# A change to a kernel

A Trainium2 kernel in raw Bass. Each change is traced through the code before it is run; then its result is given, and at the end why.

## The inputs

From the reference program:

~~~python
D_MODEL = 1024
BATCH = 1
SEQ = 2048
DEPTH = 1
CHUNK = 64
EPS = 1e-6
GDN_HEADS = 4
GDN_DK = 128
GDN_DV = 128
GDN_QK_W = GDN_HEADS * GDN_DK
GDN_V_W = GDN_HEADS * GDN_DV
CONV_WIDTH = 4
CONV_CH = 2 * GDN_QK_W + GDN_V_W
ATTN_Q_HEADS = 8
ATTN_KV_HEADS = 2
ATTN_GROUP = ATTN_Q_HEADS // ATTN_KV_HEADS
ATTN_HEAD_DIM = 64
ATTN_Q_W = ATTN_Q_HEADS * ATTN_HEAD_DIM
ATTN_KV_W = ATTN_KV_HEADS * ATTN_HEAD_DIM
WINDOW = 128
WINDOW_CHUNKS = WINDOW // CHUNK
MIX_W = GDN_V_W + ATTN_Q_W
D_FF = 4 * D_MODEL
IN_SIZES = [GDN_QK_W, GDN_QK_W, GDN_V_W, GDN_V_W, GDN_HEADS, GDN_HEADS, ATTN_Q_W, ATTN_KV_W, ATTN_KV_W]
IN_COLS = sum(IN_SIZES)
IN_SPLITS = [sum(IN_SIZES[:i + 1]) for i in range(len(IN_SIZES) - 1)]
kernel_name = 'hybrid_gdn_swa_streaming_block'
_drawn_inputs = setup_inputs
def setup_inputs(seed: int = 0) -> dict:
    key = jax.random.key(seed)
    ks = jax.random.split(key, 16)
    f32 = jnp.float32
    x = jax.random.normal(ks[0], (BATCH, SEQ, D_MODEL), f32)
    norm1_w = 1.0 + 0.02 * jax.random.normal(ks[1], (DEPTH, D_MODEL), f32)
    w_in = jax.random.normal(ks[2], (DEPTH, D_MODEL, IN_COLS), f32) * D_MODEL ** -0.5
    conv_w = jax.random.normal(ks[3], (DEPTH, CONV_WIDTH, CONV_CH), f32) * CONV_WIDTH ** -0.5
    a_log = jnp.log(jax.random.uniform(ks[4], (DEPTH, GDN_HEADS), f32, minval=1.0, maxval=16.0))
    dt = jnp.exp(jax.random.uniform(ks[5], (DEPTH, GDN_HEADS), f32,
                                    minval=float(np.log(1e-3)), maxval=float(np.log(1e-1))))
    dt_bias = dt + jnp.log(-jnp.expm1(-dt))
    gdn_norm_w = 1.0 + 0.02 * jax.random.normal(ks[6], (DEPTH, GDN_DV), f32)
    q_norm_w = 1.0 + 0.02 * jax.random.normal(ks[7], (DEPTH, ATTN_HEAD_DIM), f32)
    k_norm_w = 1.0 + 0.02 * jax.random.normal(ks[8], (DEPTH, ATTN_HEAD_DIM), f32)
    sinks = 0.5 * jax.random.normal(ks[9], (DEPTH, ATTN_Q_HEADS), f32)
    w_out = jax.random.normal(ks[10], (DEPTH, MIX_W, D_MODEL), f32) * MIX_W ** -0.5
    norm2_w = 1.0 + 0.02 * jax.random.normal(ks[11], (DEPTH, D_MODEL), f32)
    w1 = jax.random.normal(ks[12], (DEPTH, D_MODEL, D_FF), f32) * D_MODEL ** -0.5
    w2 = jax.random.normal(ks[13], (DEPTH, D_FF, D_MODEL), f32) * D_FF ** -0.5
    return {'x': x, 'norm1_w': norm1_w, 'w_in': w_in, 'conv_w': conv_w, 'a_log': a_log,
            'dt_bias': dt_bias, 'gdn_norm_w': gdn_norm_w, 'q_norm_w': q_norm_w,
            'k_norm_w': k_norm_w, 'sinks': sinks, 'w_out': w_out, 'norm2_w': norm2_w,
            'w1': w1, 'w2': w2}
def setup_inputs(seed=0):
    import zlib
    import numpy as np
    out = dict(_drawn_inputs(seed))
    spreads = {}
    factors = {'norm1_w': 3.592,
     'gdn_norm_w': 6.614,
     'q_norm_w': 8.0,
     'k_norm_w': 8.0,
     'sinks': 6.464,
     'norm2_w': 10.592}
    for name, (base, spread) in spreads.items():
        noise = np.random.default_rng([zlib.crc32(name.encode()), seed]).standard_normal(out[name].shape)
        drawn = base * np.exp(spread * noise) if base else spread * noise
        out[name] = __import__('jax').numpy.asarray(drawn.astype(out[name].dtype))
    for name, factor in factors.items():
        out[name] = (out[name] * factor).astype(out[name].dtype)
    return out
~~~

## The kernel

This version passes the check below. Parts that the changes do not touch are left out, as marked.

~~~python
import math
from contextlib import ExitStack
import numpy as np
import concourse.bass as bass
from concourse import mybir
F32 = mybir.dt.float32
F32R = mybir.dt.float32r
ALU = mybir.AluOpType
ACT = mybir.ActivationFunctionType
AX = mybir.AxisListType
P = 128
D = 1024
SEQ = 2048
TOK = 512
GROUPS = SEQ // TOK
TILES = TOK // P
KT = D // P
HEADS = 4
PAIRS = 4
HD = 64
KEYS = 192
# ... lines 22 to 24 left out
CONV, GATE = 12, 4
U_BA, U_AV, U_AK, U_AQ = 16, 17, 18, 19
U_PAD, U_OUT, U_MLP = 23, 24, 32
UNITS = 96
# ... lines 29 to 31 left out
C_N1, C_N2, C_CONV, C_GN, C_QN, C_KN, C_ALOG, C_DT, C_SINK = 0, 8, 16, 64, 65, 66, 67, 68, 69
N_PAR = C_SINK + 2 * PAIRS
K_ID, K_ONE, K_MEAN, K_MEANX, K_HALF, K_CAUS, K_M0, K_LEV, K_SEL = 0, 1, 2, 3, 4, 5, 6, 7, 10
N_CONST = K_SEL + 2 * HEADS
class Signal:
    def __init__(self, sem, per_group, credit=0, step=1):
        self.sem, self.per_group, self.credit, self.step = sem, per_group, credit, step
    def after(self, g, n):
        return g * (self.per_group * self.step) + n * self.step + self.credit
def build(nc, x, w, par, con, bias, out):
    with ExitStack() as ctx:
        def sb(name, shape, dt=F32, scope=ctx):
            return scope.enter_context(nc.sbuf_tensor(name, shape, dt))
        def signal(name, per_group, credit=0, step=1):
            return Signal(ctx.enter_context(nc.semaphore(name)), per_group, credit, step)
        stage = sb("stage", [P, SLOTS, KT, P])
        w_h = sb("w_h", [P, 2, KT, P], F32R)
        w_l = sb("w_l", [P, 2, KT, P], F32R)
        xs = sb("xs", [P, KT, TOK])
# ... lines 51 to 58 left out
        tail = sb("tail", [P, CONV, 3])
        row = sb("row", [64, TOK])
        cst = sb("cst", [P, N_CONST, P])
        bia = sb("bia", [P, 2, PAIRS, 2, KEYS])
        prm = sb("prm", [P, N_PAR])
        nalog = sb("nalog", [P, 1])
# ... lines 65 to 71 stand in the diff
        qkvz = sb("qkvz", [P, 16, TOK])
        with ExitStack() as s:
            raw = sb("raw", [P, 2, 3 + TOK], F32, s)
            cy = sb("cy", [P, 2, TOK], F32, s)
            nq = sb("nq", [P, 2, TOK], F32, s)
# ... lines 77 to 79 left out
            rw = sb("rw", [P, 4, TOK], F32, s)
        eg = sb("eg", [P, 2, HEADS, P])
        d1 = sb("d1", [P, 2, HEADS, P])
        dt_ = sb("dt", [P, 2, HEADS, P])
# ... lines 84 to 86 left out
        kb = sb("kb", [P, 2, HEADS, P])
# ... lines 88 to 98 left out
        ps = ctx.enter_context(nc.psum_tensor("ps", [P, 8, 512], F32))
        SC0, PT, OV, NS, A0 = 0, 2, 3, 4, 6
        def ring(a, k):
            return 4 + 2 * a + k % 2
# ... lines 103 to 108 stand in the diff
        MAX, NMAX, SUM, SDIF, SEXP, RDEN = (slice(2 * i, 2 * i + 2) for i in range(6))
        def first_half(m, l):
            return m.rearrange("p (n two b) -> p n two b", two=2, b=2 << l)[:, :, 0, :]
        def flat(m):
# ... lines 113 to 119 stand in the diff
        w_hi = signal("w_hi", UNITS)
        w_lo = signal("w_lo", UNITS, credit=SLOTS)
        unit_done = signal("unit_done", UNITS, credit=2)
        x_loaded = signal("x_loaded", 1, step=16)
        next_loaded = [signal(f"next_loaded{i}", 1, step=16) for i in range(XPARTS)]
        y_stored = signal("y_stored", KT, step=16)
        N1, N2 = ({n: signal(f"{n}{i}", c) for n, c in
# ... lines 127 to 129 left out
        raw_ready = signal("raw_ready", 3 * CONV, credit=6)
        tap_done = signal("tap_done", 4 * CONV)
        silu_done = signal("silu_done", CONV, credit=2)
        z_ready = signal("z_ready", GATE)
        copied = signal("copied", 6)
        nsq_ready = signal("nsq_ready", NORMS)
        nsum_done = signal("nsum_done", NORMS)
# ... lines 137 to 151 stand in the diff
        y_ready = signal("y_ready", TILES * LEVELS)
        t_ready = signal("t_ready", TILES * LEVELS)
        x_ready = signal("x_ready", TILES * LEVELS)
        s_ready = signal("s_ready", TILES * HEADS)
        A = {n: signal(n, TILES * PAIRS) for n in
# ... lines 157 to 159 left out
        alo = signal("alo", TILES)
        pads = signal("pads", 1)
        res = signal("res", KT + 2 * KT, credit=1)
        fb_ready = signal("fb_ready", 32, credit=2)
# ... lines 164 to 166 left out
        block = ctx.enter_context(nc.Block())
        @block.sync
# ... lines 169 to 177 stand in the diff
                        sp.wait_ge(w_lo.sem, w_lo.after(g, i * SLOTS + (s + 1 - SLOTS)))
                        load(i * SLOTS + s, s)
            sp.wait_ge(w_lo.sem, w_lo.after(GROUPS, 1 - SLOTS))
            load(0, 0)
        @block.gpsimd
        def _(pool):
            def load_next(g):
                for i in range(XPARTS):
# ... lines 186 to 193 stand in the diff
                    pool.wait_ge(B["eg_r"].sem, B["eg_r"].after(g, t + 1))
                    nc.gpsimd.tensor_tensor(q_tile, q_tile, eg[:, t % 2], ALU.mult).then_inc(B["qd_r"].sem, 1)
                pool.wait_ge(unit_done.sem, unit_done.after(g, U_MLP + 32 + 16))
                pool.nop(nofuse=True)
                load_next((g + 1) % GROUPS)
                for m in range(KT):
                    pool.wait_ge(res.sem, res.after(g, 2 * KT + m + 1))
                    pool.nop(nofuse=True)
# ... lines 202 to 209 stand in the diff
        def _(act):
            def split_hi(g, u, n=0):
                s, b = n % SLOTS, n % 2
                act.wait_ge(w_loaded[s].sem, w_loaded[s].after(g, u_div(u, n) + 1))
                act.wait_ge(unit_done.sem, unit_done.after(g, u + (n - 1)))
                act.copy(w_h[:, b], stage[:, s]).then_inc(w_hi.sem, 1)
# ... lines 216 to 219 left out
            def root(N, g):
                act.wait_ge(N["mean_done"].sem, N["mean_done"].after(g, 1))
                act.activation(rt[:], ps[:, OV, :], ACT.Ln, bias=eps[:, 0:1]).then_inc(N["rt_ln"].sem, 1)
                act.wait_ge(N["rt_ln"].sem, N["rt_ln"].after(g, 1))
                act.activation(rt[:], rt[:], ACT.Exp, scale=-0.5).then_inc(N["rt_ready"].sem, 1)
            def n1_square(g, k):
                part = next_loaded[k // (KT // XPARTS)]
                act.wait_ge(part.sem, part.after(g, 1))
                square(N1, g, k, x_next[:, k])
# ... lines 229 to 235 stand in the diff
            act.sem_inc(raw_ready.sem, 6)
            act.sem_inc(silu_done.sem, 2)
            split_hi(0, 0)
            for k in range(KT):
                n1_square(0, k)
            root(N1, 0)
            for k in range(KT):
# ... lines 243 to 266 stand in the diff
                def norm_root(n):
                    act.wait_ge(nsum_done.sem, nsum_done.after(g, n + 1))
                    act.activation(rr[:, n % 2], ps[:, NS + n % 2, :], ACT.Ln, bias=eps[:, 0:1]).then_inc(nln_done.sem, 1)
                    act.wait_ge(nln_done.sem, nln_done.after(g, n + 1))
# ... lines 271 to 291 stand in the diff
                act.wait_ge(vt_ready.sem, vt_ready.after(g, 1))
                act.wait_ge(vt_sum.sem, vt_sum.after(g, 1))
                act.copy(vt[:, 1:], heads(OV)).then_inc(vt_ready.sem, 1)
                for j in range(PAIRS):
# ... lines 296 to 301 stand in the diff
                def exps(n):
                    b = n % 2
# ... lines 304 to 310 left out
                    act.activation(att[:, b, SEXP], att[:, b, SDIF], ACT.Exp).then_inc(A["es_r"].sem, 1)
# ... lines 312 to 314 left out
                for q in range(TILES // 2):
                    def tick(k):
                        if 0 <= k - 2 < 2 * PAIRS:
                            pt_copy(q * 2 * PAIRS + k - 2)
                        if k < 2 * PAIRS:
                            exps(q * 2 * PAIRS + k)
                    def att_out(a):
                        t = 2 * q + a
                        act.wait_ge(p_ov.sem, p_ov.after(g, t + 1))
# ... lines 324 to 339 stand in the diff
                    tick(1)
                    for l in range(LEVELS + 1):
                        for a in range(2):
                            if l:
                                n = q * 2 * LEVELS + 2 * (l - 1) + a
                                act.wait_ge(p_x.sem, p_x.after(g, n + 1))
                                act.copy(xi[:, a], heads(ring(a, 3 * l + 1))).then_inc(x_ready.sem, 1)
# ... lines 347 to 362 left out
                        act.activation(dt_[:, a], heads(PT), ACT.Ln, bias=eps[:, 0:1]).then_inc(B["oln"].sem, 1)
# ... lines 364 to 418 left out
        def _(dve):
            def own(sig, g, n):
                dve.wait_ge(sig.sem, sig.after(g, n))
# ... lines 422 to 432 left out
            def n1_norm(g, k):
                if k >= 2:
                    own(N1["h_ready"], g, k - 1)
                dve.scalar_tensor_tensor(out=ht[:, k % 2], in0=x_next[:, k], scalar=prm[:, C_N1 + k:C_N1 + k + 1],
                                         in1=rt[:], op0=ALU.mult, op1=ALU.mult).then_inc(ht_ready.sem, 1)
            def n1_low(g, k):
                dve.wait_ge(N1["hh_ready"].sem, N1["hh_ready"].after(g, k + 1))
                dve.tensor_tensor(h_l[:, k], ht[:, k % 2], h_h[:, k].bitcast(F32), ALU.subtract).then_inc(N1["h_ready"].sem, 1)
            dve.memset(eps[:], EPS).then_inc(init_done, 1)
            dve.memset(state[:], 0.0)
            dve.memset(tail[:], 0.0)
# ... lines 444 to 450 stand in the diff
            dve.wait_ge(init_done, 2)
            dve.sem_inc(w_lo.sem, SLOTS)
            dve.sem_inc(res.sem, 1)
            dve.sem_inc(fb_ready.sem, 2)
# ... lines 455 to 458 left out
            dve.wait_ge(N1["rt_ready"].sem, N1["rt_ready"].after(0, 1))
# ... lines 460 to 464 left out
            with dve.Fori(0, GROUPS) as g:
# ... lines 466 to 488 left out
                def norm_apply(n):
                    dve.wait_ge(nrr_ready.sem, nrr_ready.after(g, n + 1))
                    dst = kn[:, HD:] if n == 8 else src(n)
                    scale = (float(P) ** -0.5 if n < 4 else 1.0 if n < 8 else
                             prm[:, C_KN:C_KN + 1] if n == 8 else prm[:, C_QN:C_QN + 1])
                    if n == 8:
                        dve.tensor_copy(kn[:, 0:HD], kn[:, TOK:]).then_inc(normed.sem, 1)
                        own(normed, g, 9)
                    dve.scalar_tensor_tensor(out=dst, in0=src(n), scalar=scale, in1=rr[:, n % 2],
                                             op0=ALU.mult, op1=ALU.mult).then_inc(normed.sem, 1)
                rd = [0]
                def row_step(ins):
# ... lines 501 to 515 stand in the diff
                norm_apply(1)
# ... lines 517 to 548 stand in the diff
                def scores(n):
# ... lines 550 to 555 stand in the diff
                    dve.tensor_reduce(att[:, b, MAX], ss[:, b], AX.X, ALU.max).then_inc(A["amax"].sem, 1)
                    own(A["amax"], g, n + 1)
                    sink = nsink[:, 2 * j:2 * j + 2]
                    dve.scalar_tensor_tensor(out=att[:, b, NMAX], in0=att[:, b, MAX], scalar=-1.0,
                                             in1=sink, op0=ALU.mult, op1=ALU.min).then_inc(A["nmax"].sem, 1)
                    own(A["nmax"], g, n + 1)
                    dve.tensor_tensor(att[:, b, SDIF], att[:, b, NMAX], sink, ALU.subtract).then_inc(A["sdiff"].sem, 1)
# ... lines 563 to 572 left out
                for q in range(TILES // 2):
# ... lines 574 to 578 left out
                    def att_out(a):
                        t = 2 * q + a
                        tile = slice(t * P, t * P + P)
                        dve.wait_ge(ahi.sem, ahi.after(g, t + 1))
                        dve.tensor_tensor(h_l[:, 4:8, tile], heads(OV), h_h[:, 4:8, tile].bitcast(F32),
                                          ALU.subtract).then_inc(alo.sem, 1)
                    def w(s, a):
# ... lines 586 to 607 stand in the diff
                        dve.tensor_tensor(d1[:, a], heads(ring(a, 1)), dt_[:, a], ALU.mult).then_inc(B["db_r"].sem, 1)
                        w(B["db_r"], a)
                        w(B["p_gg"], a)
                        dve.tensor_tensor(at_[:, a], heads(ring(a, 0)), d1[:, a], ALU.mult).then_inc(B["at_r"].sem, 1)
                        w(B["at_r"], a)
                        dve.tensor_tensor(xi[:, a], at_[:, a], per_head(cst[:, K_M0, :]), ALU.mult).then_inc(B["x0a"].sem, 1)
                        w(B["x0a"], a)
                        dve.tensor_tensor(xi[:, a], xi[:, a], per_head(I), ALU.add).then_inc(B["x0"].sem, 1)
                    for a in range(2):
                        w(B["p_kq"], a)
                        dve.tensor_tensor(qk[:, a], heads(ring(a, 1)), dt_[:, a], ALU.mult).then_inc(B["qk_r"].sem, 1)
                    def key_value(a):
# ... lines 620 to 631 stand in the diff
                    for l in range(LEVELS):
                        for a in range(2):
                            n = q * 2 * LEVELS + 2 * l + a
                            dve.wait_ge(p_y.sem, p_y.after(g, n + 1))
                            dve.tensor_tensor(flat(d1[:, a])[:, 0:256].rearrange("p (h c) -> p h c", h=HEADS),
                                              ps[:, ring(a, 3 * l + (l == 0)), 0:256].rearrange("p (h c) -> p h c", h=HEADS),
                                              cst_lev(cst, l).unsqueeze(1).to_broadcast([P, HEADS, 64]),
                                              ALU.mult).then_inc(y_ready.sem, 1)
# ... lines 640 to 670 left out
                                          ALU.subtract).then_inc(B["mlo"].sem, 1)
# ... lines 672 to 688 left out
                                             op1=ALU.subtract).then_inc(N2["h_ready"].sem, 1)
# ... lines 690 to 725 left out
                for s in range(16):
# ... lines 727 to 730 left out
                    if s == 9:
                        dve.wait_ge(N1["rt_ready"].sem, N1["rt_ready"].after(g + 1, 1))
# ... lines 733 to 737 left out
        @block.tensor
# ... lines 739 to 758 stand in the diff
                pe.wait_ge(N["acc_ready"].sem, N["acc_ready"].after(g, KT))
# ... lines 760 to 771 stand in the diff
                    else:
                        pe.wait_ge(z_ready.sem, z_ready.after(g, m - 1))
                    unit(g, CONV, m, A0 + m % 2, hid)
                def norm_sum(n):
                    pe.wait_ge(nsq_ready.sem, nsq_ready.after(g, n + 1))
                    mm(ps[:, NS + n % 2, :], cst[:, K_ONE if n < 8 else K_HALF, :], nq[:, n % 2]).then_inc(nsum_done.sem, 1)
# ... lines 778 to 789 left out
                for t in range(TILES):
                    last = pe.transpose(heads(OV)[:, t], avr[:, t * P:t * P + P], I)
# ... lines 792 to 797 left out
                def sc(n):
# ... lines 799 to 801 left out
                    for e in range(2):
                        r = slice(HD * e, HD * e + HD)
                        last = mm(ps[:, SC0 + e, 0:KEYS], aq[r, j, t * P:t * P + P], kn[r, t * P:t * P + KEYS])
                    last.then_inc(A["p_sc"].sem, 1)
                def pt(n):
                    pe.wait_ge(A["p_ready"].sem, A["p_ready"].after(g, n + 1))
                    o = ps[:, PT, :].rearrange("p (e c k) -> p e c k", e=2, c=2)
                    for e in range(2):
                        for c in range(2):
                            last = pe.transpose(o[:, e, c], pp[:, n % 2, e, c * P:c * P + P], I)
                    last.then_inc(A["p_pt"].sem, 1)
                def ov(n):
# ... lines 814 to 819 left out
                    for e in range(2):
                        r = slice(HD * e, HD * e + HD)
                        for c in range(2):
                            last = mm(heads(OV)[r, j], vt[:, t + c, r], pts[:, n % 2, e, c], c == 0, c == 1)
# ... lines 824 to 827 left out
                for q in range(TILES // 2):
# ... lines 829 to 835 left out
                    def w(s, a):
                        pe.wait_ge(s.sem, s.after(g, 2 * q + a + 1))
                    def four(o, f, sig):
                        for h in range(HEADS):
                            last = f(o[:, h], h)
                        last.then_inc(sig.sem, 1)
# ... lines 842 to 854 stand in the diff
                        four(heads(ring(a, 0)), lambda o, h: mm(o, cst[0:64, K_SEL + 4 + h, :], row[0:64, (2 * q + a) * P:(2 * q + a + 1) * P]), B["p_gr"])
                        four(heads(ring(a, 1)), lambda o, h: mm(o, cst[0:64, K_SEL + h, :], row[0:64, (2 * q + a) * P:(2 * q + a + 1) * P]), B["p_br"])
                    def transposes(a):
                        four(heads(PT), lambda o, h: pe.transpose(o, part(1, a)[:, h], I), B["p_kt"])
                        four(heads(OV), lambda o, h: pe.transpose(o, part(2, a)[:, h], I), B["p_vt"])
# ... lines 860 to 866 stand in the diff
                        four(heads(ring(a, 1)), lambda o, h: mm(o, part(1, a)[:, h], part(0, a)[:, h]), B["p_kq"])
                    for a in range(2):
                        w(B["x0"], a)
                        four(heads(ring(a, 0)), lambda o, h: pe.transpose(o, xi[:, a, h], I), B["p_t0"])
# ... lines 871 to 901 left out
                    def values(a):
# ... lines 903 to 906 left out
                        for h in range(HEADS):
                            mm(o[:, h], xi[:, a, h], part(2, a)[:, h], True, False)
                            last = mm(o[:, h], ti[:, a, h], state[:, h], False, True)
                        last.then_inc(B["p_vv"].sem, 1)
                    def state_and_out(a):
# ... lines 912 to 914 left out
                        for h in range(HEADS):
                            mm(o[:, h], state[:, h], part(0, a)[:, h], True, False)
                            last = mm(o[:, h], d1[:, a, h], qk[:, a, h], False, True)
                        last.then_inc(B["p_oo"].sem, 1)
                        four(heads(ring(a, 1)), lambda o, h: mm(o, part(1, a)[:, h], d1[:, a, h]), B["p_su"])
                    def out_mean(a):
# ... lines 921 to 923 left out
                        mm(ps[:, PT, :], cst[:, K_MEAN, :], flat(at_[:, a])).then_inc(B["p_on"].sem, 1)
# ... lines 925 to 928 left out
                    state_and_out(1)
# ... lines 930 to 946 stand in the diff
                    hidden = (lambda k: ff_h[:, 8 * kq + k], lambda k: ff_l[:, 8 * kq + k])
# ... lines 948 to 971 stand in the diff
                            for s in range(4):
                                down(half, i, s)
                        if half and quarter == 0:
                            mean(N1, g + 1)
# ... lines 976 to 1030 left out
        for half in range(2):
# ... lines 1032 to 1049 left out
def kernel(x, norm1_w, w_in, conv_w, a_log, dt_bias, gdn_norm_w, q_norm_w, k_norm_w, sinks, w_out, norm2_w, w1, w2):
    import concourse.bacc as bacc
    from concourse.bass_utils import run_bass_kernel_spmd
    (x, norm1_w, w_in, conv_w, a_log, dt_bias, gdn_norm_w, q_norm_w, k_norm_w, sinks, w_out, norm2_w, w1, w2) = (
        np.asarray(a) for a in (x, norm1_w, w_in, conv_w, a_log, dt_bias, gdn_norm_w, q_norm_w, k_norm_w, sinks,
                                w_out, norm2_w, w1, w2))
    con, bias = constants()
# ... lines 1057 to 1064 left out
    ins = [nc.dram_tensor(n, a.shape, F32, kind="ExternalInput").ap() for n, a in arrays.items()]
# ... lines 1066 to 1069 left out
~~~

## The check

Each version is built for the chip and then run in the instruction-level simulator with its race detector on. The run must end, and the outputs must be finite and agree with the reference within bounds. A version can fail by a data race, a semaphore race, a deadlock, NaN or inf, wrong values, a read of memory that it has not written, or a refusal by the build. The simulator fills memory that was never written with NaN and refuses most reads of bytes that still belong to an earlier tile.

## Change 1, to the kernel above

~~~diff
--- before.py
+++ after.py
@@ -65,7 +65,7 @@
         nsink = sb("nsink", [P, 2 * PAIRS])
         eps = sb("eps", [P, 1])
         att = sb("att", [P, 2, 12])
-        sm = sb("sm", [P, 2, 28])
+        sm = sb("sm", [P, TILES, 28])
         with ExitStack() as s:
             ff_h = sb("ff_h", [P, 16, TOK], F32R, s)
             ff_l = sb("ff_l", [P, 16, TOK], F32R, s)
@@ -103,6 +103,8 @@
         def heads(b):
             return ps[:, b, :].rearrange("p (h c) -> p h c", h=HEADS)
         I = cst[:, K_ID, :]
+        R64, A4 = slice(0, 64), slice(32, 36)
+        X, E, U, L = (rw[R64, i] for i in range(4))
         def wide(v):
             return v.unsqueeze(2).to_broadcast([P, HEADS, P])
         BETA, GC, NGC, DGC, EGC, CB, CD = (slice(4 * i, 4 * i + 4) for i in range(7))
@@ -113,7 +115,9 @@
             return m.rearrange("p h c -> p (h c)")
         def per_head(m):
             return m.unsqueeze(1).to_broadcast([P, HEADS, P])
+        par_loaded = ctx.enter_context(nc.semaphore("par_loaded"))
         const_loaded = ctx.enter_context(nc.semaphore("const_loaded"))
+        bias_loaded = ctx.enter_context(nc.semaphore("bias_loaded"))
         init_done = ctx.enter_context(nc.semaphore("init_done"))
         init_act = ctx.enter_context(nc.semaphore("init_act"))
         w_loaded = [signal(f"w_loaded{i}", UNITS // SLOTS, step=16) for i in range(SLOTS)]
@@ -137,15 +141,16 @@
         nln_done = signal("nln_done", NORMS)
         nrr_ready = signal("nrr_ready", NORMS)
         normed = signal("normed", NORMS + 1)
-        row_act = signal("row_act", 4)
-        row_dve = signal("row_dve", 15)
+        row_act = signal("row_act", 5)
+        row_dve = signal("row_dve", 8 + TILES)
         vt_sum = signal("vt_sum", 1)
         vt_ready = signal("vt_ready", 2)
         B = {n: signal(n, TILES) for n in
              ("p_gr p_br p_gg p_kt p_vt p_kq p_t0 p_wt p_vv p_oo p_su p_on "
               "dta_r d2 db_r at_r x0a x0 qk_r vb_r kb_r kd_r o1 o2 mlo "
               "eg_r dt_r t0 wtc vnc osq_r oln orr mhi qd_r").split()}
-        B2 = {n: signal(n, 2) for n in "p_rowt tok ng c1 egt c2".split()}
+        B2 = {n: signal(n, 2) for n in ("c2",)}
+        B1 = {n: signal(n, 1) for n in "p_rowt tok ng c1 egt".split()}
         p_y = signal("p_y", TILES * LEVELS)
         p_u = signal("p_u", TILES * LEVELS)
         p_x = signal("p_x", TILES * LEVELS)
@@ -169,9 +174,8 @@
         def _(sp):
             def load(u, s, dst_wait=None):
                 sp.dma_start(stage[:, s], w[u].rearrange("p (k m) -> p k m", k=KT)).then_inc(w_loaded[s].sem, 16)
+            sp.dma_start(prm[:], par).then_inc(par_loaded, 16)
             sp.dma_start(cst[:], con).then_inc(const_loaded, 16)
-            sp.dma_start(prm[:], par).then_inc(const_loaded, 16)
-            sp.dma_start(bia[:], bias.rearrange("p (v j e k) -> p v j e k", v=2, j=PAIRS, e=2)).then_inc(const_loaded, 16)
             with sp.Fori(0, GROUPS) as g:
                 with sp.Fori(0, UNITS // SLOTS) as i:
                     for s in range(SLOTS):
@@ -186,8 +190,9 @@
                     part = slice(i * (KT // XPARTS), (i + 1) * (KT // XPARTS))
                     pool.dma_start(x_next[:, part], x[g, :, part]).then_inc(next_loaded[i].sem, 16)
             load_next(0)
-            pool.dma_start(xs[:], x[0]).then_inc(x_loaded.sem, 16)
+            pool.dma_start(bia[:], bias.rearrange("p (v j e k) -> p v j e k", v=2, j=PAIRS, e=2)).then_inc(bias_loaded, 16)
             with pool.Fori(0, GROUPS) as g:
+                pool.dma_start(xs[:], x[g]).then_inc(x_loaded.sem, 16)
                 for t in range(TILES):
                     q_tile = qkvz[:, 0:4, t * P:t * P + P]
                     pool.wait_ge(B["p_kq"].sem, B["p_kq"].after(g, t + 1))
@@ -202,8 +207,7 @@
                     pool.dma_start(out[g, :, m], xs[:, m]).then_inc(y_stored.sem, 16)
                 pool.wait_ge(y_stored.sem, y_stored.after(g, KT))
                 pool.nop(nofuse=True)
-                pool.dma_start(xs[:], x[(g + 1) % GROUPS]).then_inc(x_loaded.sem, 16)
-            pool.wait_ge(x_loaded.sem, x_loaded.after(GROUPS, 1))
+            pool.wait_ge(x_loaded.sem, x_loaded.after(GROUPS, 0))
             for part in next_loaded:
                 pool.wait_ge(part.sem, part.after(GROUPS, 1))
         @block.scalar
@@ -229,7 +233,7 @@
             def n1_high(g, k):
                 act.wait_ge(ht_ready.sem, ht_ready.after(g, k + 1))
                 act.copy(h_h[:, k], ht[:, k % 2]).then_inc(N1["hh_ready"].sem, 1)
-            act.wait_ge(const_loaded, 48)
+            act.wait_ge(par_loaded, 16)
             act.wait_ge(init_done, 1)
             act.preload_act_table_set("natural_log_exp_and_others")
             act.activation(nalog[32:36], prm[32:36, C_ALOG:C_ALOG + 1], ACT.Exp).then_inc(init_act, 1)
@@ -243,24 +247,29 @@
                 n1_high(0, k)
             with act.Fori(0, GROUPS) as g:
                 act.preload_act_table_set("silu_and_others")
-                def silu(i, s):
-                    m = i * 4 + s
+                def silu(m, s):
                     act.wait_ge(tap_done.sem, tap_done.after(g, m * 4 + 4))
                     act.activation(qkvz[:, m, :], cy[:, s % 2], ACT.Silu).then_inc(silu_done.sem, 1)
-                with act.Fori(0, CONV // 4) as i:
+                def conv_input(i, s):
+                    split_hi(g, i * 4, s + 1)
+                    act.wait_ge(unit_done.sem, unit_done.after(g, i * 4 + s + 1))
+                    act.copy(raw[:, s % 2, 3:], ps[:, A0 + s % 2, :]).then_inc(raw_ready.sem, 1)
+                    act.copy(raw[:, s % 2, 0:3], tail[:, i * 4 + s, :]).then_inc(raw_ready.sem, 1)
+                    act.wait_ge(raw_ready.sem, raw_ready.after(g, (i * 4 + s) * 3 + 2))
+                    act.nop(nofuse=True)
+                    act.copy(tail[:, i * 4 + s, :], ps[:, A0 + s % 2, TOK - 3:]).then_inc(raw_ready.sem, 1)
+                for s in range(4):
+                    conv_input(0, s)
+                    if s:
+                        silu(s - 1, s - 1)
+                with act.Fori(1, CONV // 4) as i:
                     for s in range(4):
-                        split_hi(g, i * 4, s + 1)
-                        act.wait_ge(unit_done.sem, unit_done.after(g, i * 4 + s + 1))
-                        act.copy(raw[:, s % 2, 3:], ps[:, A0 + s % 2, :]).then_inc(raw_ready.sem, 1)
-                        act.copy(raw[:, s % 2, 0:3], tail[:, i * 4 + s, :]).then_inc(raw_ready.sem, 1)
-                        act.wait_ge(raw_ready.sem, raw_ready.after(g, (i * 4 + s) * 3 + 2))
-                        act.nop(nofuse=True)
-                        act.copy(tail[:, i * 4 + s, :], ps[:, A0 + s % 2, TOK - 3:]).then_inc(raw_ready.sem, 1)
-                        if s:
-                            silu(i, s - 1)
-                    silu(i, 3)
+                        conv_input(i, s)
+                        silu(i * 4 + (s - 1), s - 1)
                 for m in range(GATE):
                     split_hi(g, CONV, m + 1)
+                    if m == 0:
+                        silu(CONV - 1, CONV - 1)
                     act.wait_ge(unit_done.sem, unit_done.after(g, CONV + m + 1))
                     act.activation(qkvz[:, 12 + m, :], ps[:, A0 + m % 2, :], ACT.Silu).then_inc(z_ready.sem, 1)
                 act.preload_act_table_set("natural_log_exp_and_others")
@@ -271,21 +280,22 @@
                     act.activation(rr[:, n % 2], rr[:, n % 2], ACT.Exp, scale=-0.5).then_inc(nrr_ready.sem, 1)
                 split_hi(g, U_BA, 1)
                 act.wait_ge(unit_done.sem, unit_done.after(g, U_BA + 1))
-                act.activation(row[0:4], ps[0:4, A0, :], ACT.Exp, scale=-1.0).then_inc(row_act.sem, 1)
-                act.activation(rw[32:36, 0], ps[32:36, A0, :], ACT.Identity, bias=prm[32:36, C_DT:C_DT + 1]).then_inc(row_act.sem, 1)
+                act.activation(X, ps[R64, A0, :], ACT.Identity, bias=prm[R64, C_DT:C_DT + 1]).then_inc(row_act.sem, 1)
+                act.copy(rw[0:32, 1], ps[0:32, A0, :]).then_inc(row_act.sem, 1)
                 norm_root(0)
                 split_hi(g, U_BA, 2)
                 act.wait_ge(unit_done.sem, unit_done.after(g, U_AV + 1))
                 act.copy(avr[:], ps[:, A0 + 1, :]).then_inc(copied.sem, 1)
-                act.wait_ge(row_dve.sem, row_dve.after(g, 3))
-                act.activation(rw[32:36, 1], rw[32:36, 1], ACT.Exp, scale=-1.0).then_inc(row_act.sem, 1)
+                act.wait_ge(row_dve.sem, row_dve.after(g, 1))
+                act.wait_ge(row_act.sem, row_act.after(g, 2))
+                act.activation(E, E, ACT.Exp, scale=-1.0).then_inc(row_act.sem, 1)
                 norm_root(1)
                 norm_root(2)
                 split_hi(g, U_BA, 3)
                 act.wait_ge(unit_done.sem, unit_done.after(g, U_AK + 1))
                 act.copy(akr[:], ps[:, A0, :]).then_inc(copied.sem, 1)
-                act.wait_ge(row_dve.sem, row_dve.after(g, 4))
-                act.activation(rw[32:36, 3], rw[32:36, 2], ACT.Ln).then_inc(row_act.sem, 1)
+                act.wait_ge(row_dve.sem, row_dve.after(g, 2))
+                act.activation(L, U, ACT.Ln).then_inc(row_act.sem, 1)
                 norm_root(3)
                 norm_root(4)
                 act.copy(vt[:, 0], vt[:, TILES]).then_inc(vt_ready.sem, 1)
@@ -296,6 +306,10 @@
                     split_hi(g, U_BA, 4 + j)
                     act.wait_ge(unit_done.sem, unit_done.after(g, U_AQ + j + 1))
                     act.copy(aq[:, j], ps[:, A0 + (U_AQ + j) % 2, :]).then_inc(copied.sem, 1)
+                    if j == 0:
+                        act.wait_ge(row_dve.sem, row_dve.after(g, 3))
+                        act.wait_ge(row_act.sem, row_act.after(g, 4))
+                        act.activation(U, L, ACT.Exp, scale=-1.0).then_inc(row_act.sem, 1)
                     norm_root(5 + 2 * j)
                     norm_root(6 + 2 * j)
                 split_hi(g, U_BA, 8)
@@ -324,16 +338,19 @@
                         act.copy(h_h[:, 4:8, t * P:t * P + P], heads(OV)).then_inc(ahi.sem, 1)
                     def w(s, a):
                         act.wait_ge(s.sem, s.after(g, 2 * q + a + 1))
-                    act.wait_ge(B2["tok"].sem, B2["tok"].after(g, q + 1))
-                    act.activation(sm[:, :, EGC], sm[:, :, GC], ACT.Exp).then_inc(B2["egt"].sem, 1)
+                    if q == 0:
+                        act.wait_ge(B1["tok"].sem, B1["tok"].after(g, 1))
+                        act.activation(sm[:, :, EGC], sm[:, :, GC], ACT.Exp).then_inc(B1["egt"].sem, 1)
+                        act.wait_ge(B1["ng"].sem, B1["ng"].after(g, 1))
                     for a in range(2):
                         w(B["d2"], a)
                         act.activation(eg[:, a], heads(ring(a, 0)), ACT.Exp).then_inc(B["eg_r"].sem, 1)
                         for h in range(HEADS):
-                            e = act.activation(dt_[:, a, h], d1[:, a, h], ACT.Exp, bias=sm[:, a, NGC][:, h:h + 1])
+                            e = act.activation(dt_[:, a, h], d1[:, a, h], ACT.Exp, bias=sm[:, 2 * q + a, NGC][:, h:h + 1])
                         e.then_inc(B["dt_r"].sem, 1)
                     tick(0)
-                    act.activation(sm[:, :, CD], sm[:, :, DGC], ACT.Exp).then_inc(B2["c2"].sem, 1)
+                    pair = slice(2 * q, 2 * q + 2)
+                    act.activation(sm[:, pair, CD], sm[:, pair, DGC], ACT.Exp).then_inc(B2["c2"].sem, 1)
                     for a in range(2):
                         w(B["p_t0"], a)
                         act.copy(ti[:, a], heads(ring(a, 0))).then_inc(B["t0"].sem, 1)
@@ -444,7 +461,7 @@
             dve.memset(row[:], 0.0)
             dve.memset(kn[:], 0.0)
             dve.memset(vt[:], 0.0)
-            dve.wait_ge(const_loaded, 48)
+            dve.wait_ge(par_loaded, 16)
             dve.tensor_scalar(nsink[:], prm[:, C_SINK:C_SINK + 8], -1.0, None, ALU.mult)
             dve.wait_ge(init_act, 1)
             dve.tensor_scalar(nalog[32:36], nalog[32:36], -1.0, None, ALU.mult).then_inc(init_done, 1)
@@ -501,15 +518,12 @@
                     ins.then_inc(row_dve.sem, 1)
                     rd[0] += 1
                     own(row_dve, g, rd[0])
-                A4 = slice(32, 36)
-                X, E, U, L = (rw[A4, i] for i in range(4))
                 split_lo(g, U_BA, 1)
                 norm_square(0)
                 norm_square(1)
-                dve.wait_ge(row_act.sem, row_act.after(g, 2))
-                row_step(dve.tensor_scalar(row[0:4], row[0:4], 1.0, None, ALU.add))
-                row_step(dve.reciprocal(row[0:4], row[0:4]))
-                row_step(dve.scalar_tensor_tensor(out=E, in0=X, scalar=-1.0, in1=X, op0=ALU.mult, op1=ALU.max))
+                dve.wait_ge(row_act.sem, row_act.after(g, 1))
+                row_step(dve.scalar_tensor_tensor(out=rw[32:64, 1], in0=rw[32:64, 0], scalar=-1.0, in1=rw[32:64, 0],
+                                                  op0=ALU.mult, op1=ALU.max))
                 norm_apply(0)
                 norm_square(2)
                 split_lo(g, U_BA, 2)
@@ -517,32 +531,34 @@
                 norm_square(3)
                 dve.wait_ge(row_act.sem, row_act.after(g, 3))
                 row_step(dve.tensor_scalar(U, E, 1.0, None, ALU.add))
+                row_step(dve.scalar_tensor_tensor(out=E, in0=U, scalar=-1.0, in1=E, op0=ALU.add, op1=ALU.subtract))
                 norm_apply(2)
                 norm_square(4)
                 split_lo(g, U_BA, 3)
                 norm_apply(3)
                 norm_square(5)
-                dve.wait_ge(row_act.sem, row_act.after(g, 4))
-                row_step(dve.scalar_tensor_tensor(out=E, in0=U, scalar=-1.0, in1=E, op0=ALU.add, op1=ALU.subtract))
-                row_step(dve.reciprocal(U, U))
-                row_step(dve.tensor_tensor(E, E, U, ALU.mult))
-                row_step(dve.tensor_tensor(L, L, E, ALU.subtract))
-                row_step(dve.scalar_tensor_tensor(out=L, in0=X, scalar=0.0, in1=L, op0=ALU.max, op1=ALU.add))
-                row_step(dve.tensor_scalar(L, L, nalog[A4], None, ALU.mult))
-                row_step(dve.memset(E, 1.0))
-                for t in range(TILES):
-                    tile = slice(t * P, t * P + P)
-                    row_step(dve.tensor_tensor_scan(row[A4, tile], rw[A4, 1, tile], rw[A4, 3, tile], 0.0,
-                                                    ALU.mult, ALU.add))
-                assert rd[0] == row_dve.per_group
                 norm_apply(4)
                 norm_square(6)
+                def rows_end():
+                    dve.wait_ge(row_act.sem, row_act.after(g, 5))
+                    row_step(dve.tensor_copy(row[0:4], rw[0:4, 2]))
+                    row_step(dve.tensor_tensor(E, E, U, ALU.mult))
+                    row_step(dve.tensor_tensor(L, L, E, ALU.subtract))
+                    row_step(dve.scalar_tensor_tensor(out=L, in0=X, scalar=0.0, in1=L, op0=ALU.max, op1=ALU.add))
+                    row_step(dve.tensor_scalar(rw[A4, 3], rw[A4, 3], nalog[A4], None, ALU.mult))
+                    for t in range(TILES):
+                        tile = slice(t * P, t * P + P)
+                        row_step(dve.tensor_tensor_scan(row[A4, tile], cst[A4, K_ONE, :], rw[A4, 3, tile], 0.0,
+                                                        ALU.mult, ALU.add))
+                    assert rd[0] == row_dve.per_group
                 for j in range(PAIRS):
                     split_lo(g, U_BA, 4 + j)
                     norm_apply(5 + 2 * j)
                     norm_square(7 + 2 * j) if 7 + 2 * j < NORMS else None
                     norm_apply(6 + 2 * j) if j < 3 else None
                     norm_square(8 + 2 * j) if 8 + 2 * j < NORMS else None
+                    if j == 1:
+                        rows_end()
                 norm_apply(12)
                 dve.memset(pp[:, :, :, 0:HD], 0.0).then_inc(pads.sem, 1)
                 split_lo(g, U_BA, 8)
@@ -550,6 +566,8 @@
                     b, j = n % 2, n % PAIRS
                     dve.wait_ge(A["p_sc"].sem, A["p_sc"].after(g, n + 1))
                     var = (g + 3) // 4 if n < PAIRS else 1
+                    if n == 0:
+                        dve.wait_ge(bias_loaded, 16)
                     dve.scalar_tensor_tensor(out=ss[:, b], in0=ps[:, SC0:SC0 + 2, 0:KEYS], scalar=HD ** -0.5,
                                              in1=bia[:, var, j], op0=ALU.mult, op1=ALU.add).then_inc(A["ss_r"].sem, 1)
                     own(A["ss_r"], g, n + 1)
@@ -586,22 +604,25 @@
                         dve.wait_ge(s.sem, s.after(g, 2 * q + a + 1))
                     def w2(s):
                         dve.wait_ge(s.sem, s.after(g, q + 1))
-                    w2(B2["p_rowt"])
-                    dve.tensor_copy(sm[:, :, 0:8].rearrange("p a (c h) -> p a c h", c=2),
-                                    ps[:, PT, 0:128].rearrange("p (a c h) -> p a c h", a=2, c=2)[:, :, :, 0:4]
-                                    ).then_inc(B2["tok"].sem, 1)
-                    w2(B2["tok"])
-                    dve.tensor_scalar(sm[:, :, NGC], sm[:, :, GC], -1.0, None, ALU.mult).then_inc(B2["ng"].sem, 1)
+                    if q == 0:
+                        dve.wait_ge(B1["p_rowt"].sem, B1["p_rowt"].after(g, 1))
+                        dve.tensor_copy(sm[:, :, 0:8].rearrange("p t (c h) -> p t c h", c=2),
+                                        ps[:, PT, 0:256].rearrange("p (t c h) -> p t c h", t=TILES, c=2)[:, :, :, 0:4]
+                                        ).then_inc(B1["tok"].sem, 1)
+                        own(B1["tok"], g, 1)
+                        dve.tensor_scalar(sm[:, :, NGC], sm[:, :, GC], -1.0, None, ALU.mult).then_inc(B1["ng"].sem, 1)
                     for a in range(2):
                         w(B["p_gr"], a)
                         dve.tensor_tensor(d1[:, a], heads(ring(a, 0)), per_head(cst[:, K_CAUS, :]),
                                           ALU.add).then_inc(B["dta_r"].sem, 1)
-                        dve.tensor_tensor(sm[:, a, DGC].unsqueeze(2), heads(ring(a, 0))[:, :, P - 1:P],
-                                          sm[:, a, GC].unsqueeze(2), ALU.subtract).then_inc(B["d2"].sem, 1)
+                        t = 2 * q + a
+                        dve.tensor_tensor(sm[:, t, DGC].unsqueeze(2), heads(ring(a, 0))[:, :, P - 1:P],
+                                          sm[:, t, GC].unsqueeze(2), ALU.subtract).then_inc(B["d2"].sem, 1)
                     tick(0)
-                    w2(B2["egt"])
-                    dve.scalar_tensor_tensor(out=sm[:, :, CB], in0=sm[:, :, EGC], scalar=-1.0, in1=sm[:, :, BETA],
-                                             op0=ALU.mult, op1=ALU.mult).then_inc(B2["c1"].sem, 1)
+                    if q == 0:
+                        own(B1["egt"], g, 1)
+                        dve.scalar_tensor_tensor(out=sm[:, :, CB], in0=sm[:, :, EGC], scalar=-1.0, in1=sm[:, :, BETA],
+                                                 op0=ALU.mult, op1=ALU.mult).then_inc(B1["c1"].sem, 1)
                     for a in range(2):
                         w(B["p_br"], a)
                         w(B["dt_r"], a)
@@ -620,12 +641,12 @@
                         t = 2 * q + a
                         tile = slice(t * P, t * P + P)
                         w(B["p_vt"], a)
-                        dve.tensor_tensor(qkvz[:, 8:12, tile], heads(OV), wide(sm[:, a, BETA]), ALU.mult).then_inc(B["vb_r"].sem, 1)
+                        dve.tensor_tensor(qkvz[:, 8:12, tile], heads(OV), wide(sm[:, t, BETA]), ALU.mult).then_inc(B["vb_r"].sem, 1)
                         w(B["p_kt"], a)
-                        w2(B2["c1"])
-                        dve.tensor_tensor(kb[:, a], heads(PT), wide(sm[:, a, CB]), ALU.mult).then_inc(B["kb_r"].sem, 1)
+                        own(B1["c1"], g, 1)
+                        dve.tensor_tensor(kb[:, a], heads(PT), wide(sm[:, t, CB]), ALU.mult).then_inc(B["kb_r"].sem, 1)
                         w2(B2["c2"])
-                        dve.tensor_tensor(qkvz[:, 4:8, tile], heads(PT), wide(sm[:, a, CD]), ALU.mult).then_inc(B["kd_r"].sem, 1)
+                        dve.tensor_tensor(qkvz[:, 4:8, tile], heads(PT), wide(sm[:, t, CD]), ALU.mult).then_inc(B["kd_r"].sem, 1)
                     key_value(0)
                     tick(1)
                     key_value(1)
@@ -739,20 +760,20 @@
         def _(pe):
             def mm(o, a, b, start=True, stop=True):
                 return pe.matmul(o, a, b, start=start, stop=stop)
-            def unit(g, u, n, bank, rhs, start=True, stop=True, first=None):
+            def unit(g, u, n, bank, rhs, start=True, stop=True, first=None, order=range(KT)):
                 b = n % 2
                 r_h, r_l = rhs
                 pe.wait_ge(w_lo.sem, w_lo.after(g, u + (n + 1)))
                 o = ps[:, bank, :]
-                for k in range(KT):
+                for k in order:
                     if first:
                         first(k)
-                    mm(o, w_h[:, b, k], r_h(k), start and k == 0, False)
+                    mm(o, w_h[:, b, k], r_h(k), start and k == order[0], False)
                     mm(o, w_h[:, b, k], r_l(k), False, False)
-                    last = mm(o, w_l[:, b, k], r_h(k), False, stop and k == KT - 1)
+                    last = mm(o, w_l[:, b, k], r_h(k), False, stop and k == order[-1])
                 last.then_inc(unit_done.sem, 1)
             hid = (lambda k: h_h[:, k], lambda k: h_l[:, k])
-            pe.wait_ge(const_loaded, 48)
+            pe.wait_ge(const_loaded, 16)
             pe.wait_ge(init_done, 2)
             pe.sem_inc(unit_done.sem, 2)
             def mean(N, g):
@@ -760,12 +781,12 @@
                 mm(ps[:, OV, :], cst[:, K_MEANX, :], acc[:]).then_inc(N["mean_done"].sem, 1)
             mean(N1, 0)
             with pe.Fori(0, GROUPS) as g:
-                pe.wait_ge(N1["h_ready"].sem, N1["h_ready"].after(g, KT))
-                pe.nop(nofuse=True)
+                def n1_ready(k):
+                    pe.wait_ge(N1["h_ready"].sem, N1["h_ready"].after(g, k + 1))
                 with pe.Fori(0, CONV // 4) as i:
                     for s in range(4):
                         pe.wait_ge(raw_ready.sem, raw_ready.after(g, (i * 4 + s) * 3 - 3))
-                        unit(g, i * 4, s, A0 + s % 2, hid)
+                        unit(g, i * 4, s, A0 + s % 2, hid, first=n1_ready if s == 0 else None)
                 for m in range(GATE):
                     if m < 2:
                         pe.wait_ge(raw_ready.sem, raw_ready.after(g, (CONV + m) * 3 - 3))
@@ -842,13 +863,11 @@
                     def part(i, a):
                         return qkvz[:, 4 * i:4 * i + 4, (2 * q + a) * P:(2 * q + a + 1) * P]
                     tick(0)
-                    if q:
-                        w(B["oln"], -1)
-                        pe.nop(nofuse=True)
-                    for a in range(2):
-                        last = pe.transpose(ps[:, PT, 64 * a:64 * a + 64], row[0:64, (2 * q + a) * P:(2 * q + a + 1) * P],
-                                            cst[0:64, K_ID, 0:64])
-                    last.then_inc(B2["p_rowt"].sem, 1)
+                    if q == 0:
+                        for t in range(TILES):
+                            last = pe.transpose(ps[:, PT, 64 * t:64 * t + 64], row[0:64, t * P:(t + 1) * P],
+                                                cst[0:64, K_ID, 0:64])
+                        last.then_inc(B1["p_rowt"].sem, 1)
                     for a in range(2):
                         if q:
                             w(B["o1"], a - 2)
@@ -860,7 +879,10 @@
                     for a in range(2):
                         w(B["eg_r"], a)
                         four(heads(ring(a, 0)), lambda o, h: mm(o, part(1, a)[:, h], part(1, a)[:, h]), B["p_gg"])
-                    pe.wait_ge(B2["tok"].sem, B2["tok"].after(g, q + 1))
+                    if q == 0:
+                        pe.wait_ge(B1["tok"].sem, B1["tok"].after(g, 1))
+                    else:
+                        w(B["oln"], -1)
                     transposes(0)
                     for a in range(2):
                         w(B["db_r"], a)
@@ -930,17 +952,25 @@
                     out_mean(1)
                 last = pe.transpose(ps[:, SC0, 0:P], I, I)
                 last.then_inc(unit_done.sem, 1)
-                pe.wait_ge(B["mlo"].sem, B["mlo"].after(g, TILES))
-                pe.wait_ge(alo.sem, alo.after(g, TILES))
+                def mix_ready(k):
+                    if k == HEADS:
+                        pe.wait_ge(alo.sem, alo.after(g, TILES))
+                    if k == 0:
+                        pe.wait_ge(B["mlo"].sem, B["mlo"].after(g, TILES))
                 for m in range(KT):
                     if m >= 2:
                         pe.wait_ge(res.sem, res.after(g, m - 1))
-                    unit(g, U_OUT, m, m % 2, hid)
+                    unit(g, U_OUT, m, m % 2, hid, first=mix_ready if m == 0 else None,
+                         order=(4, 5, 6, 7, 0, 1, 2, 3))
                 def up(half, i, s):
                     pe.wait_ge(fb_ready.sem, fb_ready.after(g, i * 4 + (16 * half + s - 1)))
+                    if half and s == 1:
+                        pe.wait_ge(res.sem, res.after(g, 2 * KT))
                     unit(g, i * 4 + (U_MLP + 32 * half), s, s % 2, hid)
                 def down(half, i, s):
                     kq = s % 2
+                    if s == 2:
+                        pe.wait_ge(fb_ready.sem, fb_ready.after(g, 16 * half + 16))
                     if kq == 0:
                         pe.wait_ge(res.sem, res.after(g, i * 2 + (KT + KT * half + s // 2 - 1)))
                     pe.wait_ge(ff_ready.sem, ff_ready.after(g, 16 * half + 8 * kq + 8))
@@ -948,24 +978,26 @@
                     unit(g, i * 4 + (U_MLP + 16 + 32 * half), s, s // 2 % 2, hidden, kq == 0, kq == 1)
                 def next_ready(k):
                     pe.wait_ge(N2["h_ready"].sem, N2["h_ready"].after(g, k + 1))
-                pe.wait_ge(res.sem, res.after(g, KT))
+                pe.wait_ge(res.sem, res.after(g, KT - 1))
                 for s in range(4):
                     if s == 0:
                         unit(g, U_MLP, 0, 0, hid, first=next_ready)
                         mean(N2, g)
                     else:
+                        if s == 1:
+                            pe.wait_ge(res.sem, res.after(g, KT))
                         up(0, 0, s)
                 with pe.Fori(1, 4) as i:
                     for s in range(4):
                         up(0, i, s)
                 for half in range(2):
                     if half:
-                        pe.wait_ge(res.sem, res.after(g, 2 * KT))
+                        pe.wait_ge(res.sem, res.after(g, 2 * KT - 1))
                         pe.nop(nofuse=True)
                         with pe.Fori(0, 4) as i:
                             for s in range(4):
                                 up(1, i, s)
-                    pe.wait_ge(fb_ready.sem, fb_ready.after(g, 16 * half + 16))
+                    pe.wait_ge(fb_ready.sem, fb_ready.after(g, 16 * half + 15))
                     pe.nop(nofuse=True)
                     for quarter in range(2):
                         with pe.Fori(2 * quarter, 2 * quarter + 2) as i:
~~~

### Trace

1. Hunks in order.
 - `sm` grows from 2 to `TILES` slots.
 - - `X,E,U,L` become 64-row views of `rw`.
 - New `par_loaded` and `bias_loaded`; `const_loaded` is 16.
 - `row_act` 5, `row_dve` 12; `p_rowt tok ng c1 egt` move to per-group `B1`.
 - SP loads `prm`, then `cst`; Pool loads `bia`, and `xs` at the top of each group.
 - - Act: the silu pipeline runs across loop trips, gate math is rewritten, the `EGC` exp on `sm` is once per group.
 - DVE: `rows_end` at j==1, bias wait at n==0, `sm` indexed by t.
 - PE: `unit` gains `order`; per-k waits `n1_ready` and `mix_ready`; `res` and `fb_ready` waits split by bank; the row transposes of four tiles go at q==0; the `oln` wait moves.

2. Constants. Does DVE read `cst` with no wait on its DMA? The first printed read is the scan, `cst[A4, K_ONE, :]`. Before its loop DVE waits `N1["rt_ready"]`. Act raises that in `root`, after `mean_done`, and PE issues `mean(N1, 0)` only after `pe.wait_ge(const_loaded, 16)`. `prm` is waited on by both Act and DVE through `par_loaded`. `bia` is first read in `scores`, where n==0 waits `bias_loaded`. Ordered.

3. `xs`. Pool loads `x[g]` at trip g, after the previous trip's `y_stored.after(g, KT)`. Completions before use in group g total 16(g+1), the same as before. The end waits for 4*16 = 64, which is exactly four loads. No buffer is refilled while a store still reads it.

4. Silu shift. Trip i=1, s=0: `conv_input(1,0)` fills `raw[0]`, then `silu(3, -1)` reads `cy[-1 % 2 = 1]`, and channel 3 is odd, so the slot agrees. Is `raw[0]` still being tapped for channel 2? `silu(2, 2)` ran at the end of the peeled s=3 and waited `tap_done` for m=2. For i=2, s=0 `silu(7)` uses slot 1. The last, `silu(11, 11)`, uses slot 1 in the gate section, after `split_hi(g, CONV, 1)`. `conv_input(m)` depends on PE unit m, which needs `raw_ready` through channel m-2 only, so the delay makes no cycle. Total silus: 3+8+1 = 12 = `CONV`.

5. Gate rows. Act: X (1), copy to `rw[0:32,1]` (2). DVE waits 1 and writes `rw[32:64,1]` = |X|, which is disjoint from Act's rows; `row_dve` is 1. Act waits `row_dve` 1 and `row_act` 2, then E = exp(-E) (3). DVE: U = E+1 (2), E = (U-1)-E (3). Act: L = ln U after 2; it reads U while step 3 only reads U and writes E. At j==0 Act waits `row_dve` 3 and `row_act` 4, then U = exp(-L) (5). DVE then does copy 4, product 5, subtract 6, max-add 7, scale 8, scans 9 to 12. 8+4 = 12 matches the assert.
 Rows 0:4 give exp(-ln(1+exp(-b))), a sigmoid. Rows 32:36 give max(x,0) + ln U - err/U, the softplus as before. `K_ONE` serves the sum of squares for the first eight norms, so its rows supply the scan's former 1.0. All 64 rows of X and E are written before being read.

6. Does that chain hang? `norm_apply(1)` on DVE precedes its wait for `row_act` 3, and `norm_root(1)` on Act follows E's exp, which needs only `row_dve` 1. At j==0 Act's wait for `row_dve` 3 is met by steps before the PAIRS loop. `rows_end` at j==1 needs Act's j==0 work, whose AQ unit 19 needs `split_lo(g, U_BA, 3)`, already issued. It advances.

7. Are `row` bytes finished before PE transposes them? `split_lo(g, U_BA, 6)` at j==2 is issued after `rows_end`, whose last scan DVE has waited for. PE unit 22 = `U_AQ + 3` waits on `w_lo` for it before the tiles start.

8. `sm`, q=0: four transposes fill 4*64 = 256 columns of `PT`; the copy views them as t=4, c=2, h=32 and takes 0:4. `ng` waits `tok`; Act waits `tok` for EGC and `ng` before the bias read; `c1` waits `egt`. q=1: DGC slots 2 and 3 precede `d2`, and `pair` = 2:4 gives CD, `c2` reaching 2. The next group's `tok` write follows DVE's own last reads, and Act's NGC reads were waited on through `dt_r`.

9. Removed at q=1: the `tok` wait and the early `oln` wait. Can `transposes(0)` overwrite `OV` while DVE's `att_out(1)` reads it? PE first waits `eg_r` of q=1; Act raises it after `d2` of q=1, which DVE issues after its q=0 `alo` work. `PT`: `w(B["oln"], -1)` at q=1 asks for 2, so the last Ln read is over. `p_gr` and `p_br` still wait `w(B["o1"], a - 2)`, tile a's `o1`. For a=0 the lost `oln` of tile 1 concerns `PT`, not ring banks 4 and 5. `d1` reuse: DVE waits `p_gr`, which PE issues after its `p_su` matmuls. These accesses keep an order.

10. `n1_ready`: at s==0 all eight k waits run, so s=1..3 find complete `h_h` and `h_l`; later trips repeat satisfied waits.
 `mix_ready`: order (4,5,6,7,0,1,2,3) meets k==4 == `HEADS` first and waits `alo`, then k==0 waits `mlo`. Start is tied to `order[0]` and stop to `order[-1]` = 3. The Trainium skill says the first matmul of a group must clear the written bits; k=4 now does so, and for the default order it is k=0.

11. MLP banks. `res` has credit 1, so `after(g, KT-1)` means m=0..6 read: bank 0 is free for unit 0, and s==1 waits `KT` for bank 1. `fb_ready` at 16*half+15 means j=0..14 read; down s=0,1 use `s // 2 % 2` = bank 0 (last j=14), and s==2 waits 16 before bank 1. Half 1: `2*KT-1` frees bank 0; `up(1,i,1)` waits `2*KT`. The Trainium skill says engines collide per bank and quadrant; every pair here is in separate banks or waited for.

12. Legality: partition starts are 0 and 32; DVE's scan inputs both start at 32; PSUM is read by Act and DVE only. `prm[R64, C_DT]` is covered by the full `prm` DMA; the host fill of those rows is left out, and the extra rows are not copied into `row`.

13. Weighing: no fault followed from any step. The riskiest new access is `transposes(0)` at q=1 into `OV` and `PT` without the old `tok` wait; `w(B["eg_r"], a)` and `w(B["oln"], -1)` close it. The forecast is a pass, with residual doubt over left-out readers of the touched buffers.

Verdict before the run: it passes the check (chance of passing: 80 in 100).

### Result

The version passed the check.

## Why change 1 passed

A near version deadlocked:

~~~text
DeadlockException: Deadlock detected!
simulate(): machine quiescent with 5 timeline(s) still parked — deadlock:
  The program has branches, so an instruction said to be still to come may never run.
  Core 0: PL is stuck at I-276 (EventSemaphore): x_loaded (Sem112) is 64 and must be >= 80. Everything found on this core that adds to it has run; PL I-142 (DMACopy, kernel.py:195) is the last in program order.
  Core 0: SP is stuck at I-6516 (EventSemaphore, just after kernel.py:176): barrier_Pool_Activation_PE_DVE_SP_release (Sem97) is 0 and must be >= 1. PL I-6519 (EventSemaphore) would add 4, but comes 5 instructions after I-276, where PL is stuck.
[cut]
~~~

From that version to this one:

~~~diff
--- before.py
+++ after.py
@@ -208,5 +208,5 @@
                 pool.wait_ge(y_stored.sem, y_stored.after(g, KT))
                 pool.nop(nofuse=True)
-            pool.wait_ge(x_loaded.sem, x_loaded.after(GROUPS, 1))
+            pool.wait_ge(x_loaded.sem, x_loaded.after(GROUPS, 0))
             for part in next_loaded:
                 pool.wait_ge(part.sem, part.after(GROUPS, 1))
~~~

The easiest place to break is the count on `x_loaded`. The change drops one load before Pool's loop and one at the foot of each trip, and puts `pool.dma_start(xs[:], x[g])` at the top of each trip. The old order made 1 + 4 = 5 loads, or 80; the new one makes 4, or 64. With `step=16`, `per_group` 1 and no credit, `x_loaded.after(GROUPS, 1)` is 80 and `x_loaded.after(GROUPS, 0)` is 64. The passing version's tail wait uses the second.

The near version differs in that line alone. Its message has Pool at I-276 with `x_loaded` at 64, needing 80, and everything that adds to it already run. SP then parks at the barrier release, because the Pool instruction that would add 4 comes 5 instructions after I-276.

The rule comes from the code and the message: a final wait may ask for no more than the increments the program makes.

A refill also has to be ordered after the stores' reads of `xs`. Trip g+1's load follows `pool.wait_ge(y_stored.sem, y_stored.after(g, KT))` on Pool. The Trainium skill says that a DMA's full completion count is what shows it finished, and that wait asks for all eight stores.

On a chip. No chip run of this version is shown, and a pass in the simulator leaves that open.

The trace in hindsight. The forecast was right. Step 3 decided it: four loads give 64 and the tail asks for 64, the exact point where the near version hung.

Step 6 is false in "which needs only `row_dve` 1": Act also waits `row_act.after(g, 2)` before that exp. Both of those increments come from Act's own two earlier instructions, so the finding of no hang stands. The other counts recheck: 12 silus, 12 row steps, `oln` at 2, seven `res` and fifteen `fb_ready` increments.

Step 9 puts `att_out` before the next `d2` by left-out lines, and step 12 leaves the host fill of `prm` open. The pass settles both for the simulator only. Step 13 ranked the `OV` and `PT` reuse above the load count; the near run shows only the latter failing.

To carry over. When a change moves a prefetch from the foot of a loop to its top and drops the load before the loop, recount every increment of that semaphore and compare the total with each wait on it, the one after the loop included.
